# A change to a kernel

A Trainium2 kernel in raw Bass. Each change is traced through the code before it is run; then its result is given, and at the end why.

## The inputs

From the reference program:

~~~python
D_MODEL = 1024
BATCH = 1
SEQ = 256
DEPTH = 2
DEC_BATCH = 1
DEC_SEQ = 32
PAST_LEN = 256
CHUNK = 64
D_RNN = D_MODEL
RNN_BLOCKS = 16
RNN_BW = D_RNN // RNN_BLOCKS
CONV_W = 4
RG_C = 8.0
HEAD_DIM = 64
N_Q_HEADS = D_MODEL // HEAD_DIM
N_KV_HEADS = 2
GQA = N_Q_HEADS // N_KV_HEADS
WINDOW = 128
WIN_CHUNKS = WINDOW // CHUNK
ROPE_THETA = 10000.0
N_EXPERTS = 64
TOP_K = 8
N_GROUPS = 8
TOPK_GROUPS = 4
D_EXPERT = 256
D_SHARED = 256
ROUTED_SCALE = 2.5
MOE_BLOCK = 128
DN_ALPHA = (2 * DEPTH) ** 0.25
DN_BETA = (8 * DEPTH) ** -0.25
LN_EPS = 1e-5
Q_OFF = D_RNN
K_OFF = Q_OFF + N_Q_HEADS * HEAD_DIM
V_OFF = K_OFF + N_KV_HEADS * HEAD_DIM
GR_OFF = V_OFF + N_KV_HEADS * HEAD_DIM
GA_OFF = GR_OFF + D_MODEL
IN_COLS = GA_OFF + D_MODEL
kernel_name = 'hawk_swa_moe_streaming_step'
~~~

The reference program's inputs, by name, type and shape:

~~~text
x_prompt: float32 [1, 256, 1024]
x_sample: float32 [1, 32, 1024]
cache_k: float32 [2, 1, 128, 2, 64]
cache_v: float32 [2, 1, 128, 2, 64]
state_h: float32 [2, 1, 1024]
state_conv: float32 [2, 1, 3, 1024]
w_in: float32 [2, 1024, 4352]
conv_w: float32 [2, 4, 1024]
conv_b: float32 [2, 1024]
w_a: float32 [2, 16, 64, 64]
b_a: float32 [2, 1024]
w_x: float32 [2, 16, 64, 64]
b_x: float32 [2, 1024]
a_param: float32 [2, 1024]
sinks: float32 [2, 16]
w_br_rnn: float32 [2, 1024, 1024]
w_br_attn: float32 [2, 1024, 1024]
w_out: float32 [2, 1024, 1024]
ln1_g: float32 [2, 1024]
ln1_b: float32 [2, 1024]
w_router: float32 [2, 1024, 64]
e_bias: float32 [2, 64]
w1: float32 [2, 64, 1024, 256]
w3: float32 [2, 64, 1024, 256]
w2: float32 [2, 64, 256, 1024]
ws1: float32 [2, 1024, 256]
ws3: float32 [2, 1024, 256]
ws2: float32 [2, 256, 1024]
ln2_g: float32 [2, 1024]
ln2_b: float32 [2, 1024]
~~~

## The kernel

This version passes the check below. Parts that the changes do not touch are left out, as marked.

~~~python
from contextlib import ExitStack
import concourse.bass as bass
from concourse import mybir
F32 = mybir.dt.float32
F32R = mybir.dt.float32r
I32 = mybir.dt.int32
ALU = mybir.AluOpType
ACT = mybir.ActivationFunctionType
AX_X = mybir.AxisListType.X
P = 128
D = 1024
KC = D // P
TP, TS = 256, 32
T = TP + TS
TOK = [(0, 128), (128, 128), (256, 32)]
NT = len(TOK)
HD = 64
NQ = D // HD
NKV = 2
CONV_W = 4
RG_C = 8.0
NE, TOPK, NG, TOPG = 64, 8, 8, 4
EPG = NE // NG
DE = 256
ME = DE // P
ROUTED_SCALE = 2.5
SCALE = HD ** -0.5
WIN = 128
PAST = 256
CHUNK = 64
LN_EPS = 1e-5
Q_OFF, K_OFF = D, 2 * D
V_OFF = K_OFF + NKV * HD
GR_OFF = V_OFF + NKV * HD
GA_OFF = GR_OFF + D
CAP = 64
QUAD = 4
NQUAD = NE // QUAD
MAX_ROUNDS = -(-T // CAP)
XC = (CONV_W - 1) + TP + (CONV_W - 1) + TS
US = TP + (CONV_W - 1)
U = US + TS
V_CW, V_CB, V_BA, V_BX, V_AP, V_G1, V_B1, V_G2, V_B2, V_H0, V_CS = 0, 4, 5, 6, 7, 8, 9, 10, 11, 12, 13
NV = 16
CONSTS = dict(ident=P, upper=P, ones=P, mask=3 * P, cos=T, sin=T, iota=QUAD * CAP, pads=4, thr=MAX_ROUNDS - 1, valid=NT, blank=NT)
# ... lines 46 to 49 left out
NCONST = _n
BIG = 1.0e30
MARK = -3.0e38
Z_RNN, Z_Q, Z_K, Z_V, Z_LRU, Z_GATE, Z_OUT, Z_FILL1, Z_SH2, Z_FILL2, Z_N = 0, 8, 16, 17, 18, 34, 50, 58, 66, 74, 82
Z_HALF = Z_N // 2
Z_FIRST = KC // 2
PIECES = ([("in", 256 * j) for j in range(4)] + [("q", j) for j in range(4)] + [("in", K_OFF)]
# ... lines 57 to 59 left out
ND = len(PIECES)
D_IN, D_Q, D_KV, D_G, D_BR, D_OUT, D_ROUTER = 0, 4, 8, 9, 17, 25, 29
RING = 3
DMAS = {"q": 4, "br_attn": 2}
SLOT_INC = [sum(16 * DMAS.get(PIECES[d][0], 1) for d in range(s, ND, RING)) for s in range(RING)]
PARAM_DMAS = 2 * 17
CH = 145
FREE = 1
def piece_landed(L, d):
    return L * SLOT_INC[d % RING] + sum(16 * DMAS.get(PIECES[x][0], 1) for x in range(d % RING, d + 1, RING))
def z_count(L, i):
    return Z_FIRST + L * Z_HALF + i // 2
def build(nc, inp, out, depth, alpha):
    with ExitStack() as ctx:
        def sb(name, shape, dt=F32, scope=ctx):
            return scope.enter_context(nc.sbuf_tensor(name, shape, dt))
        def sem(name):
            return ctx.enter_context(nc.semaphore(name))
        ps = ctx.enter_context(nc.psum_tensor("ps", [P, 8, 512], F32))
        cst = sb("cst", [P, NCONST])
        C = {k: cst[:, C_AT[k]:C_AT[k] + w] for k, w in CONSTS.items()}
# ... lines 81 to 113 left out
        S = sb("S", [P, 2, 2, 3 * P], scope=s1)
# ... lines 115 to 130 left out
        uF, aF, gxF, glF = (f[:, 0:KC * U] for f in (B2f, B2f, B3f, B4f))
        s2 = ExitStack()
        xh = sb("xh", [P, NT, D], F32R, scope=s2)
        xl = sb("xl", [P, NT - 1, D], F32R, scope=s2)
        s2a = ExitStack()
        tok = sb("tok", [P, NT, D], scope=s2a)
        s2a.close()
        xg = sb("xg", [P, KC, QUAD * CAP], scope=s2)
        oh = sb("oh", [P, NT, QUAD * CAP], F32R, scope=s2)
        ohT = sb("ohT", [P, 2, T], F32R, scope=s2)
        sil = sb("sil", [P, DE], scope=s2)
        hid = sb("hid", [P, DE], scope=s2)
        hidT = sb("hidT", [P, ME, 2 * CAP], scope=s2)
        hs = sb("hs", [P, ME, T], scope=s2)
        s2b = ExitStack()
        rt = sb("rt", [P, NT, NE], scope=s2b)
        rt2 = sb("rt2", [P, NT, NE], scope=s2b)
        m8 = sb("m8", [P, NT, NG, 8], scope=s2b)
        gsp = sb("gsp", [P, NT, 12], scope=s2b)
        gs2 = sb("gs2", [P, NT, 12], scope=s2b)
        g8 = sb("g8", [P, NT, 8], scope=s2b)
        gm = sb("gm", [P, NT, NG], scope=s2b)
        t8 = sb("t8", [P, NT, 8], scope=s2b)
        sel = sb("sel", [P, NT, NE], scope=s2b)
        score = sb("score", [P, NT, NE], scope=s2b)
        tr = sb("tr", [P, NT, 8], scope=s2b)
        rs = sb("rs", [P, 8], scope=s2b)
        s2b.close()
        yh = sb("yh", [P, D], F32R, scope=s2)
        yl = sb("yl", [P, D], F32R, scope=s2)
        iota = sb("iota_w", [P, QUAD * CAP], scope=s2)
        gsl = sb("gsl", [P, 2], scope=s2)
        ffT = sb("ffT", [P, KC, T], scope=s2)
        s2.close()
        raw = B1f[:, 0:2 * depth * P].rearrange("p (k l c) -> p k l c", k=2, l=depth)
        consts_in = sem("consts_in")
        params_in = sem("params_in")
        x_in = sem("x_in")
        rows_ready = sem("rows_ready")
        rows_kept = sem("rows_kept")
        dense_in = [sem(f"dense_in{s}") for s in range(RING)]
        w13_in = [sem(f"w13_in{e}") for e in range(QUAD)]
# ... lines 173 to 196 left out
        out_kept = sem("out_kept")
        kv_stored = sem("kv_stored")
        states_stored = sem("states_stored")
        y_stored = sem("y_stored")
# ... lines 201 to 229 left out
        sh_ready = sem("sh_ready")
        sh_silu = sem("sh_silu")
# ... lines 232 to 235 left out
        w13_done = sem("w13_done")
        silu_done = sem("silu_done")
        hid_ready = sem("hid_ready")
        w2_done = sem("w2_done")
        hid_turned = sem("hid_turned")
        hidT_ready = sem("hidT_ready")
        yh_ready = sem("yh_ready")
        yl_ready = sem("yl_ready")
        ohT_full = sem("ohT_full")
        ohT_ready = sem("ohT_ready")
        c_full = sem("c_full")
        c_added = sem("c_added")
# ... lines 248 to 250 left out
        def carry_wait(eng):
            eng.sem_inc(wait_carried[eng.engine], 1)
        @block.sync
        def _(sp):
# ... lines 255 to 310 left out
            def load_w13(L, i, u):
                for e in (2 * u, 2 * u + 1):
                    at = L * NE + i * QUAD + e
                    for j, w in enumerate(("w1", "w3")):
                        src = inp[w].rearrange("l e (p k) c -> (l e) p (k c)", k=KC)[bass.ds(at, 1)]
                        sp.dma_start(experts[:, e, j, :], src.rearrange("o p x -> p (o x)")).then_inc(w13_in[e], 16)
            def load_w2(L, i, u):
                for e in (2 * u, 2 * u + 1):
                    at = L * NE + i * QUAD + e
                    src = inp["w2"].rearrange("l e (m p) c -> (l e) p m c", p=P)[bass.ds(at, 1)]
                    dst = experts[:, e, 2, :].rearrange("p (m c) -> p m c", m=ME)
                    sp.dma_start(dst, src.rearrange("o p m c -> p (o m) c")).then_inc(w2_in[e], 16)
            done = sp.alloc_register("quads_done")
            sp.reg_mov(done, 0)
            with sp.Fori(0, depth) as L:
                for d in range(RING):
                    load_piece(L, d)
                q0 = sp.snap(done)
                sp.wait_ge(w2_done, FREE + q0 * 4)
                for u in range(2):
                    load_w13(L, 0, u)
# ... lines 332 to 337 left out
                with sp.Fori(1, nr * NQUAD) as t:
                    for u in range(2):
                        sp.wait_ge(w13_done, FREE + (q0 + t) * 2 + (u - 1))
                        load_w13(L, t % NQUAD, u)
                        sp.wait_ge(w2_done, FREE + (q0 + t) * 4 + (2 * u - 2))
                        load_w2(L, t % NQUAD, u)
                sp.reg_add(done, done, nr * NQUAD)
        @block.gpsimd
        def _(pool):
            with pool.Fori(0, depth) as L:
# ... lines 348 to 359 left out
                rows = lambda o: o[bass.ds(L, 1)].rearrange("l b t g d -> (l b t) (g d)")
                pool.dma_start(rows(out["v_prompt"]), v[:, 1, :]).then_inc(kv_stored, 16)
                pool.dma_start(rows(out["v_sample"]), v[0:TS, 2, :]).then_inc(kv_stored, 16)
                pool.wait_ge(out_kept, 2 * L + 1)
                carry_wait(pool)
                pool.dma_start(rows(out["k_prompt"]), k_rows[:, 0, :]).then_inc(kv_stored, 16)
                pool.dma_start(rows(out["k_sample"]), k_rows[0:TS, 1, :]).then_inc(kv_stored, 16)
                pool.wait_ge(out_kept, 2 * L + 2)
                carry_wait(pool)
# ... lines 369 to 373 left out
                pool.dma_start(crow(out["conv_sample"]), st_rows[5 * KC:8 * KC, :]).then_inc(states_stored, 16)
                pool.wait_ge(kv_stored, (L + 1) * 64)
                pool.wait_ge(states_stored, (L + 1) * 64)
            pool.wait_ge(y_rows, 2 * NT)
# ... lines 378 to 382 left out
        def _(pe):
            mm, transpose = nc.tensor.matmul, nc.tensor.transpose
            def bank_of(L, i):
                pe.wait_ge(z_free[i % 2], z_count(L, i))
                return ps[:, i % 2, :]
            def over_features(bank, d, col, rhs, n):
                w = dense[:, d % RING, :].rearrange("p (k c) -> p k c", k=KC)
                for k in range(KC):
                    last = mm(bank[:, 0:n], w[:, k, col:col + P], rhs(k), start=k == 0, stop=k == KC - 1)
                return last
            def piece(L, d):
                pe.wait_ge(dense_in[d % RING], piece_landed(L, d))
            def fill_xT(wait):
                for c in range(KC):
                    wait(c)
                    for t, (at, n) in enumerate(TOK):
                        last = transpose(ps[:, c % 2, at:at + n], tok[0:n, t, c * P:c * P + P], ident[0:n, 0:n])
                    last.then_inc(z_ready[c % 2], 1)
            def to_tokens(src):
                for t, (at, n) in enumerate(TOK):
                    for h in range(2):
                        for c in range(4):
                            last = transpose(ps[0:n, 2 + 2 * t + h, c * P:c * P + P], src[:, 4 * h + c, at:at + n], ident)
                        last.then_inc(tok_ps, 1)
            for s in (w13_done, w2_done, c_full, ohT_full):
                pe.sem_inc(s, FREE)
            pe.wait_ge(consts_in, 16)
            pe.wait_ge(params_in, PARAM_DMAS * 16)
            for l in range(depth):
                transpose(ps[:, 2, l * P:l * P + P], raw[:, 0, l, :], ident)
                last = transpose(ps[:, 3, l * P:l * P + P], raw[:, 1, l, :], ident)
            last.then_inc(rows_ready, 1)
            pe.wait_ge(x_in, 32)
            fill_xT(lambda c: pe.wait_ge(z_free[c % 2], c // 2) if c >= 2 else None)
            pe.wait_ge(rows_kept, 2)
            done = pe.alloc_register("quads_done")
            pe.reg_mov(done, 0)
            with pe.Fori(0, depth) as L:
                xk = lambda k: xT[:, k, :]
# ... lines 422 to 437 left out
                for t, (at, n) in enumerate(TOK):
                    for k in range(KC):
                        last = mm(bank[0:n, t * P:t * P + P], xT[:, k, at:at + n], w[:, k, P:2 * P], start=k == 0, stop=k == KC - 1)
                last.then_inc(z_ready[Z_V % 2], 1)
                pe.wait_ge(wax_in, (L + 1) * 64)
                for c in range(KC):
                    pe.wait_ge(u_ready, L * KC + c + 1)
                    for j in range(2):
                        bank = bank_of(L, Z_LRU + 2 * c + j)
                        mm(bank[:, 0:U], wax[:, j, c, :], u_[:, c, :], start=True, stop=True).then_inc(z_ready[j], 1)
                pe.wait_ge(q_ready, L * (KC + 1) + KC + 1)
                transpose(ps[:, 7, 0:P], kT[:, TP - WIN:TP], ident)
# ... lines 450 to 540 left out
                for t, (at, n) in enumerate(TOK):
                    for k in range(KC):
                        last = mm(ps[0:n, 2, t * NE:t * NE + NE], xT[:, k, at:at + n], w[:, k, :], start=k == 0, stop=k == KC - 1)
                last.then_inc(logits, 1)
                for j in range(2):
                    piece(L, D_ROUTER + 1 + j)
                    for m in range(ME):
                        last = over_features(ps[:, 4 + 2 * j + m, :], D_ROUTER + 1 + j, m * P, xk, T)
                    last.then_inc(sh_ready, 1)
                pe.wait_ge(sel_ready, L + 1)
                for t in range(NT):
                    o = ps[:, 3, t * NE:t * NE + NE]
                    for x in range(t):
                        mm(o, C["ones"], sel[:, x, :], start=x == 0, stop=False)
                    mm(o, C["upper"], sel[:, t, :], start=t == 0, stop=True)
                for t in range(NT):
                    last = mm(ps[:, 3, NT * NE:(NT + 1) * NE], C["ones"], sel[:, t, :], start=t == 0, stop=t == NT - 1)
                last.then_inc(ranks, 1)
                d = D_ROUTER + 3
                piece(L, d)
                pe.wait_ge(sh_hid, (L + 1) * 2)
                w = dense[:, d % RING, :].rearrange("p (m c) -> p m c", m=ME)
                for c in range(KC):
                    bank = bank_of(L, Z_SH2 + c)
                    for m in range(ME):
                        last = mm(bank[:, 0:T], w[:, m, c * P:c * P + P], hs[:, m, :], start=m == 0, stop=m == ME - 1)
                    last.then_inc(z_ready[c % 2], 1)
                def gather(n):
                    pe.wait_ge(oh_ready, n + 1)
                    for j in range(4):
                        if j >= 2:
                            pe.wait_ge(xg_kept, n * 4 + (j - 1))
                        for k in (2 * j, 2 * j + 1):
                            o = ps[:, j % 2, k % 2 * 256:k % 2 * 256 + 256]
                            x = slice(k * P, k * P + P)
                            if k == 0:
                                pe.wait_ge(xh_ready, (L + 1) * NT)
                                pe.wait_ge(xl_ready, (L + 1) * NT)
                            for t in range(NT - 1):
                                mm(o, xh[:, t, x], oh[:, t, :], start=t == 0, stop=False)
                                mm(o, xl[:, t, x], oh[:, t, :], start=False, stop=False)
                            last = mm(o, xh[0:2 * TS, NT - 1, x], oh[0:2 * TS, NT - 1, :], start=False, stop=True)
                        last.then_inc(xg_full, 1)
                def up(n, u):
                    pe.wait_ge(xg_kept, n * 4 + 4)
                    pe.wait_ge(hidT_ready, FREE + n * 2 + u)
                    for e in (2 * u, 2 * u + 1):
                        pe.wait_ge(w13_in[e], (n + 1) * 32)
                    for k in range(KC):
                        for e in (2 * u, 2 * u + 1):
                            last = mm(ps[e % 2 * CAP:(e % 2 + 1) * CAP, 2, :], xg[:, k, e * CAP:e * CAP + CAP],
                                      experts[:, e, 0:2, k * DE:k * DE + DE], start=k == 0, stop=k == KC - 1)
                    last.then_inc(w13_done, 1)
                def turn(n, u):
                    pe.wait_ge(hid_ready, FREE + n * 2 + u + 1)
                    for m in range(ME):
                        last = transpose(ps[:, 2, m * P:m * P + P], hid[:, m * P:m * P + P], ident)
                    last.then_inc(hid_turned, 1)
                def down(n, u):
                    pe.wait_ge(hidT_ready, FREE + n * 2 + u + 1)
                    pe.wait_ge(yl_ready, FREE + (n * 2 + u) * 2)
                    for e in (2 * u, 2 * u + 1):
                        pe.wait_ge(w2_in[e], (n + 1) * 16)
                    for b in range(2):
                        for m in range(ME):
                            for e in (2 * u, 2 * u + 1):
                                last = mm(ps[e % 2 * CAP:(e % 2 + 1) * CAP, 3 + b, :], hidT[:, m, e % 2 * CAP:(e % 2 + 1) * CAP],
                                          experts[:, e, 2, m * D + b * 512:m * D + b * 512 + 512], start=m == 0, stop=m == ME - 1)
                        last.then_inc(w2_done, 1)
                def slots_to_tokens(n, i, u):
                    pe.wait_ge(ohT_ready, FREE + n * 2 + u)
                    o = oh[:, :, u * P:u * P + P].bitcast(F32)
                    for t, (at, r) in enumerate(TOK):
                        transpose(ps[:, 7, at:at + r], o[0:r, t, :], ident[0:r, 0:r])
                    for t in range(NT):
                        g = gate[:, t, bass.ds(i * QUAD + 2 * u, 2)]
                        last = mm(ps[:, 7, T:T + 2], o[:, t, :], g, start=t == 0, stop=t == NT - 1)
                    last.then_inc(ohT_full, 1)
                def combine(n, u):
                    p = n * 2 + u
                    pe.wait_ge(ohT_ready, FREE + p + 1)
                    pe.wait_ge(yl_ready, FREE + p * 2 + 2)
                    for c in range(KC):
                        pe.wait_ge(c_added, FREE + p * KC + max(c - 1, 0))
                        o = ps[:, 5 + c % 2, 0:T]
                        mm(o, yh[:, c * P:c * P + P], ohT[:, u, :], start=True, stop=False)
                        mm(o, yl[:, c * P:c * P + P], ohT[:, u, :], start=False, stop=True).then_inc(c_full, 1)
                def quad(n, i, first=False, last=False):
                    up(n, 0)
                    if not first:
                        combine(n - 1, 1)
                    turn(n, 0)
                    slots_to_tokens(n, i, 1)
                    down(n, 0)
                    up(n, 1)
                    combine(n, 0)
                    turn(n, 1)
                    if not last:
                        gather(n + 1)
                        slots_to_tokens(n + 1, i + 1, 0)
                    down(n, 1)
                for b in range(2):
                    pe.wait_ge(z_free[b], z_count(L, Z_SH2 + KC))
                pe.wait_ge(rounds_set, L + 1)
                carry_wait(pe)
                nr = pe.value_load(rounds[0:1, 0:1], min_val=1, max_val=MAX_ROUNDS)
                with pe.Fori(0, nr) as r:
                    q = pe.snap(done)
                    gather(q)
                    slots_to_tokens(q, 0, 0)
                    quad(q, 0, first=True)
                    with pe.Fori(1, NQUAD - 1) as i:
                        quad(q + i, i)
                    quad(q + (NQUAD - 1), NQUAD - 1, last=True)
                    combine(q + (NQUAD - 1), 1)
                    pe.reg_add(done, done, NQUAD)
                pe.wait_ge(c_added, FREE + pe.snap(done) * (2 * KC))
                to_tokens(ffT)
                pe.wait_ge(tok_act, (2 * L + 2) * NT)
                pe.wait_ge(tok_dve, (2 * L + 2) * NT)
                fill_xT(lambda c: bank_of(L, Z_FILL2 + c))
            for b in range(2):
                pe.wait_ge(z_free[b], Z_FIRST + depth * Z_HALF)
            to_tokens(xT)
        @block.scalar
        def _(act):
            activation = nc.scalar.activation
            act.sem_inc(hidT_ready, FREE)
            def rows_of(w, at, n, l):
                act.dma_start(raw[at * KC:(at + n) * KC, 0, l, :], w).then_inc(params_in, 16)
# ... lines 671 to 684 left out
            def z_item(L, i):
                act.wait_ge(z_ready[i % 2], z_count(L, i) + 1)
                return ps[:, i % 2, :]
            for c in range(0, KC, 2):
                act.wait_ge(z_ready[0], c // 2 + 1)
                activation(xT[:, c, :], ps[:, 0, 0:T], ACT.Copy).then_inc(z_free[0], 1)
            def norm_rows(L, k):
                for t, (at, n) in enumerate(TOK):
                    act.wait_ge(var_ready, (2 * L + k) * NT + (t + 1))
                    activation(mv[0:n, t, 1:2], mv[0:n, t, 1:2], ACT.Sqrt).then_inc(dev_ready, 1)
                for t, (at, n) in enumerate(TOK):
                    act.wait_ge(norm_set, (2 * L + k) * NT + (t + 1))
                    activation(tok[0:n, t, 512:D], ps[0:n, 3 + 2 * t, :], ACT.Identity, bias=mv[0:n, t, 0:1],
                               scale=mv[0:n, t, 1:2]).then_inc(tok_act, 1)
            def norm_back(L, g, b, first):
                for c in range(0, KC, 2):
                    bank = z_item(L, first + c)
                    activation(xT[:, c, :], bank[:, 0:T], ACT.Identity, bias=prm[:, b * KC + c:b * KC + c + 1],
                               scale=prm[:, g * KC + c:g * KC + c + 1]).then_inc(z_free[0], 1)
            done = act.alloc_register("quads_done")
            act.reg_mov(done, 0)
            with act.Fori(0, depth) as L:
                act.wait_ge(neg_abs, L + 1)
                activation(small[:, 0:KC], small[:, 0:KC], ACT.Exp).then_inc(exp_abs, 1)
                act.wait_ge(rows_kept, 2)
                for m in range(KC):
                    bank = z_item(L, Z_RNN + m)
                    activation(B1[:, m, CONV_W - 1:CONV_W - 1 + TP], bank[:, 0:TP], ACT.Copy)
                    activation(B1[:, m, XC - TS:XC], bank[:, TP:T], ACT.Copy).then_inc(z_free[m % 2], 1)
                bank = z_item(L, Z_V)
                activation(v[:, 0:2, :], bank[:, 0:2 * P].rearrange("p (t c) -> p t c", t=2), ACT.Copy)
                activation(v[0:TS, 2, :], bank[0:TS, 2 * P:3 * P], ACT.Copy).then_inc(z_free[Z_V % 2], 1)
                act.wait_ge(layer_prm, L + 1)
                for c in range(KC):
# ... lines 719 to 724 left out
                for c in range(KC):
                    activation(a_[:, c, :], gl_[:, c, :], ACT.Exp, scale=c8[:, 0, c:c + 1]).then_inc(act_own, 1)
                act.wait_ge(act_own, (L + 1) * KC)
                for c in range(KC):
                    activation(gl_[:, c, :], gl_[:, c, :], ACT.Tanh, scale=c8[:, 1, c:c + 1]).then_inc(a_and_t, 1)
                act.wait_ge(s_max, L * (KC + 1) + 1)
                for h in range(2):
                    for a in range(2):
                        x = 2 * h + a
                        activation(S[:, 0, h, a * 160:a * 160 + 160], ps[:, 2 + h, a * 160:a * 160 + 160], ACT.Exp,
                                   bias=ats[:, 0, 1, x:x + 1], scale=SCALE, accum_out=ats[:, 0, 2, x:x + 1])
                activation(ats[:, 0, 4, :], ats[:, 0, 3, :], ACT.Exp).then_inc(s_exp, 1)
                act.wait_ge(s_pT, L * (KC + 1) + 1)
                ptc = PTa[:, 0, :, :].rearrange("p h x -> p (h x)")
                ptn = PTa[0:TS, 1, :, :].rearrange("p h x -> p (h x)")
                for h in range(2):
                    activation(ptc[:, h * 256:h * 256 + 256], ps[:, 4 + h, 0:256], ACT.Copy)
                    last = activation(ptn[:, h * 256:h * 256 + 256], ps[0:TS, 4 + h, 256:512], ACT.Copy)
                last.then_inc(s_pT_kept, 1)
                act.wait_ge(m2_ready, (L + 1) * KC)
                activation(glF, glF, ACT.Sqrt).then_inc(mult_ready, 1)
                act.wait_ge(xc_used, L + 1)
                for c in range(KC):
# ... lines 748 to 750 left out
                    for b, (lo, hi) in enumerate(((0, TP), (TP, TP + P))):
                        for h in range(2):
                            x = 2 * b + h
                            activation(S[:, w, h, lo:hi], S[:, w, h, lo:hi], ACT.Exp, bias=ats[:, w, 1, x:x + 1],
                                       scale=SCALE, accum_out=ats[:, w, 2, x:x + 1])
                    activation(ats[:, w, 4, :], ats[:, w, 3, :], ACT.Exp).then_inc(s_exp, 1)
                    if c == KC // 2:
                        act.wait_ge(h_scan, L + 1)
                        activation(hT[:, :, 0:TP], gl_[:, :, 0:TP], ACT.Copy)
                        activation(hT[:, :, TP:T], gl_[:, :, US:U], ACT.Copy).then_inc(h_ready, 1)
                    for m in (2 * c, 2 * c + 1):
                        bank = z_item(L, Z_GATE + m)
                        dst = gr_s[:, m, :] if m < KC else ga_s[:, m - KC, :]
                        activation(dst, bank[:, 0:T], ACT.Sigmoid).then_inc(z_free[m % 2], 1)
                    act.wait_ge(s_pT, n + 1)
                    act.wait_ge(s_o, L * (KC + 1) + max(c, 1))
                    activation(PTa[:, w, 0, :], ps[:, 4, 0:3 * P], ACT.Copy)
                    activation(PTa[:, w, 1, :], ps[:, 5, 0:3 * P], ACT.Copy).then_inc(s_pT_kept, 1)
                norm_rows(L, 0)
                for t, (at, n) in enumerate(TOK):
                    act.wait_ge(tok_act, (2 * L) * NT + (t + 1))
                    act.wait_ge(tok_dve, (2 * L) * NT + (t + 1))
                    activation(xh[0:n, t, :].rearrange("p (k f) -> p f k", k=KC),
                               tok[0:n, t, :].rearrange("p (f k) -> p f k", k=KC), ACT.Copy).then_inc(xh_ready, 1)
                norm_back(L, V_G1, V_B1, Z_FILL1)
                act.wait_ge(logits, L + 1)
                act.wait_ge(score_clear, L + 1)
                activation(score[:, 0:2, :], ps[:, 2, 0:2 * NE].rearrange("p (t e) -> p t e", t=2), ACT.Sigmoid)
                activation(score[0:TS, 2, :], ps[0:TS, 2, 2 * NE:3 * NE], ACT.Sigmoid).then_inc(score_ready, 1)
                act.wait_ge(sh_ready, L * 2 + 1)
                for m in range(ME):
                    activation(hs[:, m, :], ps[:, 4 + m, 0:T], ACT.Silu).then_inc(sh_silu, 1)
                def keep_gathered(n):
                    act.wait_ge(w13_done, FREE + n * 2)
                    for j in range(4):
                        act.wait_ge(xg_full, n * 4 + (j + 1))
                        for k in (2 * j, 2 * j + 1):
                            last = activation(xg[:, k, :], ps[:, j % 2, k % 2 * 256:k % 2 * 256 + 256], ACT.Identity,
                                              bias=gperm[:, 1, k:k + 1], scale=gperm[:, 0, k:k + 1])
                        last.then_inc(xg_kept, 1)
                def silu(n, u):
                    p = n * 2 + u
                    act.wait_ge(w13_done, FREE + p + 1)
                    act.wait_ge(hid_ready, FREE + p)
                    activation(sil[:, :], ps[:, 2, 0:DE], ACT.Silu).then_inc(silu_done, 1)
                def keep_hidden(n, u):
                    p = n * 2 + u
                    act.wait_ge(w2_done, FREE + p * 2)
                    act.wait_ge(hid_turned, p + 1)
                    activation(hidT[:, :, :].rearrange("p m s -> p (m s)"), ps[:, 2, 0:ME * P], ACT.Copy).then_inc(hidT_ready, 1)
                def high_part(n, u):
                    p = n * 2 + u
                    act.wait_ge(c_full, FREE + p * KC)
                    for b in range(2):
                        act.wait_ge(w2_done, FREE + p * 2 + (b + 1))
                        activation(yh[:, 512 * b:512 * b + 512], ps[:, 3 + b, :], ACT.Copy).then_inc(yh_ready, 1)
                def quad(n, last=False):
                    silu(n, 0)
                    keep_hidden(n, 0)
                    high_part(n, 0)
                    silu(n, 1)
                    keep_hidden(n, 1)
                    if not last:
                        keep_gathered(n + 1)
                    high_part(n, 1)
                act.wait_ge(rounds_set, L + 1)
                carry_wait(act)
                nr = act.value_load(rounds[0:1, 0:1], min_val=1, max_val=MAX_ROUNDS)
                with act.Fori(0, nr) as r:
                    q = act.snap(done)
                    keep_gathered(q)
                    with act.Fori(0, NQUAD - 1) as i:
                        quad(q + i)
                    quad(q + (NQUAD - 1), last=True)
                    act.reg_add(done, done, NQUAD)
                norm_rows(L, 1)
                norm_back(L, V_G2, V_B2, Z_FILL2)
            for t, (at, n) in enumerate(TOK):
                act.wait_ge(tok_ps, (2 * depth + 0) * 2 * NT + 2 * t + 2)
                activation(tok[0:n, t, 512:D], ps[0:n, 3 + 2 * t, :], ACT.Copy).then_inc(y_rows, 1)
        @block.vector
        def _(dve):
            V = nc.vector
            steps = [0]
            before = [0]
            def link(ins, plain=False):
                steps[0] += 1
                ins.then_inc(own, 1)
                dve.wait_ge(own, before[0] + steps[0])
                if plain:
                    carry_wait(dve)
            def z_item(L, i):
                dve.wait_ge(z_ready[i % 2], z_count(L, i) + 1)
                return ps[:, i % 2, :]
            for s in (hid_ready, yl_ready, ohT_ready, c_added):
                dve.sem_inc(s, FREE)
            dve.wait_ge(rows_ready, 1)
            V.tensor_copy(prm_all[:, :, :], ps[:, 2, 0:depth * P].rearrange("p (l c) -> p l c", l=depth)).then_inc(rows_kept, 1)
# ... lines 849 to 873 left out
            def norm_back(L, g, b, first):
                for c in range(1, KC, 2):
                    bank = z_item(L, first + c)
                    V.tensor_scalar(xT[:, c, :], bank[:, 0:T], prm[:, g * KC + c:g * KC + c + 1],
                                    prm[:, b * KC + c:b * KC + c + 1], ALU.mult, ALU.add).then_inc(z_free[1], 1)
            done = dve.alloc_register("quads_done")
            dve.reg_mov(done, 0)
            with dve.Fori(0, depth) as L:
# ... lines 882 to 949 left out
                def soften(w, sinks, n):
                    m, nm, dif = ats[:, w, 0, :], ats[:, w, 1, :], ats[:, w, 3, :]
                    link(V.scalar_tensor_tensor(m, m, SCALE, sinks, ALU.mult, ALU.max))
                    link(V.tensor_scalar(nm, m, -1.0, None, ALU.mult))
                    V.tensor_tensor(dif, sinks, nm, ALU.add).then_inc(s_max, 1)
                def normalise(w, parts, n):
                    dve.wait_ge(s_exp, n)
                    den, rd = ats[:, w, 2, :], ats[:, w, 0, :]
                    link(V.tensor_tensor(den, den, ats[:, w, 4, :], ALU.add))
                    link(V.reciprocal(rd, den))
                    for x, s in enumerate(parts):
                        last = V.tensor_scalar(s, s, rd[:, x:x + 1], None, ALU.mult)
                    last.then_inc(s_norm, 1)
# ... lines 963 to 989 left out
                for c in range(KC):
                    n = L * (KC + 1) + c + 1
                    w = c % 2
                    dve.wait_ge(s_scores, n + 1)
                    dve.wait_ge(s_pT, L * (KC + 1) + max(c, 1))
                    for h in range(2):
                        last = V.tensor_tensor(S[:, w, h, :], ps[:, 2 + h, 0:3 * P], C["mask"], ALU.add)
# ... lines 997 to 1029 left out
                norm_back(L, V_G1, V_B1, Z_FILL1)
                dve.wait_ge(kv_stored, (L + 1) * 64)
                b3 = lambda x, k: x.rearrange("p (o k) -> p o k", o=1).to_broadcast((P, NT, k))
                V.tensor_copy(gsp[:, :, 8:12], b3(C["pads"], 4))
# ... lines 1034 to 1054 left out
                for t in range(NT):
                    last = V.max(t8[:, t, :], rt[:, t, :])
                link(last, plain=True)
                for t in range(NT):
                    last = V.match_replace(rt2[:, t, :], t8[:, t, :], rt[:, t, :], MARK)
# ... lines 1060 to 1068 left out
                dve.wait_ge(sh_ready, L * 2 + 2)
                for m in range(ME):
                    dve.wait_ge(sh_silu, L * ME + m + 1)
                    V.tensor_tensor(hs[:, m, :], ps[:, 6 + m, 0:T], hs[:, m, :], ALU.mult).then_inc(sh_hid, 1)
                rb = rs[:, 0:NT].rearrange("p (t o) -> p t o", o=1).to_broadcast((P, NT, NE))
                V.scalar_tensor_tensor(gate[:, :, :], gate[:, :, :], ROUTED_SCALE, rb, ALU.mult, ALU.mult).then_inc(gate_ready, 1)
# ... lines 1075 to 1078 left out
                V.tensor_copy(rank[TS:2 * TS, NT - 1, :], rank[0:TS, NT - 1, :])
                link(V.tensor_reduce(rs[:, 4:5], ps[:, 3, NT * NE:(NT + 1) * NE], AX_X, ALU.max))
                link(V.tensor_scalar(rt[:, 0, 0:MAX_ROUNDS - 1], C["thr"], rs[:, 4:5], None, ALU.is_lt))
                link(V.tensor_reduce(rs[:, 5:6], rt[:, 0, 0:MAX_ROUNDS - 1], AX_X, ALU.add))
# ... lines 1083 to 1089 left out
                for b in range(2):
                    dve.wait_ge(z_free[b], z_count(L, Z_SH2 + KC))
                def one_hot(n, i):
                    dve.wait_ge(ohT_full, FREE + n * 2)
                    shape = (P, NT, QUAD, CAP)
                    a = iota[:, :].rearrange("p (o e s) -> p o e s", o=1, e=QUAD).to_broadcast(shape)
                    b = rank[:, :, bass.ds(i * QUAD, QUAD)].rearrange("p t (e o) -> p t e o", o=1).to_broadcast(shape)
                    V.tensor_tensor(oh[:, :, :].rearrange("p t (e s) -> p t e s", e=QUAD), a, b, ALU.is_equal)\
                        .then_inc(oh_ready, 1)
                def hidden(n, u):
                    p = n * 2 + u
                    dve.wait_ge(silu_done, p + 1)
                    dve.wait_ge(ohT_ready, FREE + p + 1)
                    V.scalar_tensor_tensor(hid[:, :], ps[:, 2, DE:2 * DE], gsl[:, u:u + 1], sil[:, :], ALU.mult, ALU.mult)\
                        .then_inc(hid_ready, 1)
                def keep_turned(n, u):
                    dve.wait_ge(ohT_full, FREE + n * 2 + (u + 1))
                    V.tensor_copy(gsl[0:CAP, u:u + 1], ps[0:CAP, 7, T:T + 1])
                    V.tensor_copy(gsl[CAP:P, u:u + 1], ps[CAP:P, 7, T + 1:T + 2])
                    V.tensor_copy(ohT[:, u, :], ps[:, 7, 0:T]).then_inc(ohT_ready, 1)
                def low_part(n, u):
                    p = n * 2 + u
                    for b in range(2):
                        dve.wait_ge(yh_ready, p * 2 + (b + 1))
                        x = slice(512 * b, 512 * b + 512)
                        V.tensor_tensor(yl[:, x], ps[:, 3 + b, :], yh[:, x].bitcast(F32), ALU.subtract).then_inc(yl_ready, 1)
                def add_output(n, u):
                    p = n * 2 + u
                    dve.wait_ge(c_added, FREE + p * KC)
                    for c in range(KC):
                        dve.wait_ge(c_full, FREE + p * KC + (c + 1))
                        V.tensor_tensor(ffT[:, c, :], ps[:, 5 + c % 2, 0:T], ffT[:, c, :], ALU.add).then_inc(c_added, 1)
                def quad(n, i, first=False, last=False):
                    hidden(n, 0)
                    if not first:
                        add_output(n - 1, 1)
                    keep_turned(n, 1)
                    if not last:
                        one_hot(n + 1, i + 1)
                    low_part(n, 0)
                    hidden(n, 1)
                    add_output(n, 0)
                    if not last:
                        keep_turned(n + 1, 0)
                    low_part(n, 1)
                carry_wait(dve)
                nr = dve.value_load(rounds[0:1, 0:1], min_val=1, max_val=MAX_ROUNDS)
                with dve.Fori(0, nr) as r:
                    q = dve.snap(done)
                    one_hot(q, 0)
                    keep_turned(q, 0)
                    quad(q, 0, first=True)
                    with dve.Fori(1, NQUAD - 1) as i:
                        quad(q + i, i)
                    quad(q + (NQUAD - 1), NQUAD - 1, last=True)
                    add_output(q + (NQUAD - 1), 1)
                    V.tensor_scalar(iota[:, :], iota[:, :], float(CAP), None, ALU.add).then_inc(next_round, NQUAD)
                    dve.wait_ge(next_round, q + NQUAD)
                    dve.reg_add(done, done, NQUAD)
                stats(L, 1)
                norm_back(L, V_G2, V_B2, Z_FILL2)
            assert steps[0] == CH, steps[0]
            for t, (at, n) in enumerate(TOK):
                dve.wait_ge(tok_ps, 2 * depth * 2 * NT + 2 * t + 1)
                V.tensor_copy(tok[0:n, t, 0:512], ps[0:n, 2 + 2 * t, :]).then_inc(y_rows, 1)
def _constants():
    import numpy as np
    f = np.float32
# ... lines 1158 to 1180 left out
def kernel(**inputs):
# ... lines 1182 to 1186 left out
    depth = arrays["w_in"].shape[0]
    nc = bacc.Bacc("TRN2", target_bir_lowering=False, num_devices=1)
    inp = {k: nc.dram_tensor("in_" + k, a.shape, mybir.dt.from_np(a.dtype), kind="ExternalInput").ap() for k, a in arrays.items()}
    kv = lambda t: (depth, 1, t, NKV, HD)
# ... lines 1191 to 1193 left out
    out = {k: nc.dram_tensor("out_" + k, s, F32, kind="ExternalOutput").ap() for k, s in shapes.items()}
# ... lines 1195 to 1198 left out
~~~

## The check

Each version is built for the chip and then run in the instruction-level simulator with its race detector on. The run must end, and the outputs must be finite and agree with the reference within bounds. A version can fail by a data race, a semaphore race, a deadlock, NaN or inf, wrong values, a read of memory that it has not written, or a refusal by the build. The simulator fills memory that was never written with NaN and refuses most reads of bytes that still belong to an earlier tile. The race detector takes semaphore waits and drains, with what follows from them, as order. Queue order serves between TensorE's matmuls and transposes, except in the row-tile case below; on another engine it does not order a compute instruction's write after an earlier compute instruction's read, whatever the distance. It also counts as data races, when nothing orders them, two engines on one PSUM bank and 32-partition quadrant, reads included; two matmuls from different row tiles of one tiling mode into one bank and quadrant; and two Pool instructions in which different Q7 cores both read or both write the same 16 partitions, the cores being counted from each operand's start partition. A wait on an engine's compute instruction covers its earlier compute instructions. Most reads of SBUF or PSUM bytes last written under another tensor's name are refused, padding included.

## Change 1, to the kernel above

~~~diff
--- before.py
+++ after.py
@@ -141,7 +141,6 @@
         sil = sb("sil", [P, DE], scope=s2)
         hid = sb("hid", [P, DE], scope=s2)
         hidT = sb("hidT", [P, ME, 2 * CAP], scope=s2)
-        hs = sb("hs", [P, ME, T], scope=s2)
         s2b = ExitStack()
         rt = sb("rt", [P, NT, NE], scope=s2b)
         rt2 = sb("rt2", [P, NT, NE], scope=s2b)
@@ -155,9 +154,10 @@
         score = sb("score", [P, NT, NE], scope=s2b)
         tr = sb("tr", [P, NT, 8], scope=s2b)
         rs = sb("rs", [P, 8], scope=s2b)
+        hs = sb("hs", [P, ME, T], scope=s2b)
         s2b.close()
-        yh = sb("yh", [P, D], F32R, scope=s2)
-        yl = sb("yl", [P, D], F32R, scope=s2)
+        yh = sb("yh", [P, 2, D], F32R, scope=s2)
+        yl = sb("yl", [P, 2, D], F32R, scope=s2)
         iota = sb("iota_w", [P, QUAD * CAP], scope=s2)
         gsl = sb("gsl", [P, 2], scope=s2)
         ffT = sb("ffT", [P, KC, T], scope=s2)
@@ -404,7 +404,7 @@
                         for c in range(4):
                             last = transpose(ps[0:n, 2 + 2 * t + h, c * P:c * P + P], src[:, 4 * h + c, at:at + n], ident)
                         last.then_inc(tok_ps, 1)
-            for s in (w13_done, w2_done, c_full, ohT_full):
+            for s in (w13_done, w2_done, c_full, ohT_full, hid_turned):
                 pe.sem_inc(s, FREE)
             pe.wait_ge(consts_in, 16)
             pe.wait_ge(params_in, PARAM_DMAS * 16)
@@ -565,9 +565,9 @@
                     for m in range(ME):
                         last = mm(bank[:, 0:T], w[:, m, c * P:c * P + P], hs[:, m, :], start=m == 0, stop=m == ME - 1)
                     last.then_inc(z_ready[c % 2], 1)
-                def gather(n):
+                def gather(n, js=range(4)):
                     pe.wait_ge(oh_ready, n + 1)
-                    for j in range(4):
+                    for j in js:
                         if j >= 2:
                             pe.wait_ge(xg_kept, n * 4 + (j - 1))
                         for k in (2 * j, 2 * j + 1):
@@ -616,28 +616,30 @@
                         g = gate[:, t, bass.ds(i * QUAD + 2 * u, 2)]
                         last = mm(ps[:, 7, T:T + 2], o[:, t, :], g, start=t == 0, stop=t == NT - 1)
                     last.then_inc(ohT_full, 1)
-                def combine(n, u):
-                    p = n * 2 + u
-                    pe.wait_ge(ohT_ready, FREE + p + 1)
-                    pe.wait_ge(yl_ready, FREE + p * 2 + 2)
+                def combine(n):
+                    pe.wait_ge(ohT_ready, FREE + n * 2 + 2)
+                    pe.wait_ge(yl_ready, FREE + n * 4 + 4)
                     for c in range(KC):
-                        pe.wait_ge(c_added, FREE + p * KC + max(c - 1, 0))
+                        pe.wait_ge(c_added, FREE + n * KC + max(c - 1, 0))
                         o = ps[:, 5 + c % 2, 0:T]
-                        mm(o, yh[:, c * P:c * P + P], ohT[:, u, :], start=True, stop=False)
-                        mm(o, yl[:, c * P:c * P + P], ohT[:, u, :], start=False, stop=True).then_inc(c_full, 1)
+                        for u in range(2):
+                            mm(o, yh[:, u, c * P:c * P + P], ohT[:, u, :], start=u == 0, stop=False)
+                            last = mm(o, yl[:, u, c * P:c * P + P], ohT[:, u, :], start=False, stop=u == 1)
+                        last.then_inc(c_full, 1)
                 def quad(n, i, first=False, last=False):
                     up(n, 0)
                     if not first:
-                        combine(n - 1, 1)
+                        combine(n - 1)
+                    slots_to_tokens(n, i, 0)
                     turn(n, 0)
                     slots_to_tokens(n, i, 1)
                     down(n, 0)
                     up(n, 1)
-                    combine(n, 0)
+                    if not last:
+                        gather(n + 1, range(2))
                     turn(n, 1)
                     if not last:
-                        gather(n + 1)
-                        slots_to_tokens(n + 1, i + 1, 0)
+                        gather(n + 1, range(2, 4))
                     down(n, 1)
                 for b in range(2):
                     pe.wait_ge(z_free[b], z_count(L, Z_SH2 + KC))
@@ -647,14 +649,13 @@
                 with pe.Fori(0, nr) as r:
                     q = pe.snap(done)
                     gather(q)
-                    slots_to_tokens(q, 0, 0)
                     quad(q, 0, first=True)
                     with pe.Fori(1, NQUAD - 1) as i:
                         quad(q + i, i)
                     quad(q + (NQUAD - 1), NQUAD - 1, last=True)
-                    combine(q + (NQUAD - 1), 1)
+                    combine(q + (NQUAD - 1))
                     pe.reg_add(done, done, NQUAD)
-                pe.wait_ge(c_added, FREE + pe.snap(done) * (2 * KC))
+                pe.wait_ge(c_added, FREE + pe.snap(done) * KC)
                 to_tokens(ffT)
                 pe.wait_ge(tok_act, (2 * L + 2) * NT)
                 pe.wait_ge(tok_dve, (2 * L + 2) * NT)
@@ -777,12 +778,13 @@
                 act.wait_ge(score_clear, L + 1)
                 activation(score[:, 0:2, :], ps[:, 2, 0:2 * NE].rearrange("p (t e) -> p t e", t=2), ACT.Sigmoid)
                 activation(score[0:TS, 2, :], ps[0:TS, 2, 2 * NE:3 * NE], ACT.Sigmoid).then_inc(score_ready, 1)
+                act.wait_ge(kv_stored, (L + 1) * 64)
                 act.wait_ge(sh_ready, L * 2 + 1)
                 for m in range(ME):
                     activation(hs[:, m, :], ps[:, 4 + m, 0:T], ACT.Silu).then_inc(sh_silu, 1)
-                def keep_gathered(n):
+                def keep_gathered(n, js=range(4)):
                     act.wait_ge(w13_done, FREE + n * 2)
-                    for j in range(4):
+                    for j in js:
                         act.wait_ge(xg_full, n * 4 + (j + 1))
                         for k in (2 * j, 2 * j + 1):
                             last = activation(xg[:, k, :], ps[:, j % 2, k % 2 * 256:k % 2 * 256 + 256], ACT.Identity,
@@ -796,22 +798,26 @@
                 def keep_hidden(n, u):
                     p = n * 2 + u
                     act.wait_ge(w2_done, FREE + p * 2)
-                    act.wait_ge(hid_turned, p + 1)
+                    act.wait_ge(hid_turned, FREE + p + 1)
                     activation(hidT[:, :, :].rearrange("p m s -> p (m s)"), ps[:, 2, 0:ME * P], ACT.Copy).then_inc(hidT_ready, 1)
                 def high_part(n, u):
                     p = n * 2 + u
-                    act.wait_ge(c_full, FREE + p * KC)
+                    act.wait_ge(ohT_ready, FREE + p + 1)
+                    act.wait_ge(c_full, FREE + n * KC)
                     for b in range(2):
                         act.wait_ge(w2_done, FREE + p * 2 + (b + 1))
-                        activation(yh[:, 512 * b:512 * b + 512], ps[:, 3 + b, :], ACT.Copy).then_inc(yh_ready, 1)
+                        activation(yh[:, u, 512 * b:512 * b + 512], ps[:, 3 + b, :], ACT.Identity, scale=gsl[:, u:u + 1])\
+                            .then_inc(yh_ready, 1)
                 def quad(n, last=False):
                     silu(n, 0)
                     keep_hidden(n, 0)
                     high_part(n, 0)
                     silu(n, 1)
+                    if not last:
+                        keep_gathered(n + 1, range(2))
                     keep_hidden(n, 1)
                     if not last:
-                        keep_gathered(n + 1)
+                        keep_gathered(n + 1, range(2, 4))
                     high_part(n, 1)
                 act.wait_ge(rounds_set, L + 1)
                 carry_wait(act)
@@ -1099,9 +1105,8 @@
                 def hidden(n, u):
                     p = n * 2 + u
                     dve.wait_ge(silu_done, p + 1)
-                    dve.wait_ge(ohT_ready, FREE + p + 1)
-                    V.scalar_tensor_tensor(hid[:, :], ps[:, 2, DE:2 * DE], gsl[:, u:u + 1], sil[:, :], ALU.mult, ALU.mult)\
-                        .then_inc(hid_ready, 1)
+                    dve.wait_ge(hid_turned, FREE + p)
+                    V.tensor_tensor(hid[:, :], ps[:, 2, DE:2 * DE], sil[:, :], ALU.mult).then_inc(hid_ready, 1)
                 def keep_turned(n, u):
                     dve.wait_ge(ohT_full, FREE + n * 2 + (u + 1))
                     V.tensor_copy(gsl[0:CAP, u:u + 1], ps[0:CAP, 7, T:T + 1])
@@ -1112,37 +1117,34 @@
                     for b in range(2):
                         dve.wait_ge(yh_ready, p * 2 + (b + 1))
                         x = slice(512 * b, 512 * b + 512)
-                        V.tensor_tensor(yl[:, x], ps[:, 3 + b, :], yh[:, x].bitcast(F32), ALU.subtract).then_inc(yl_ready, 1)
-                def add_output(n, u):
-                    p = n * 2 + u
-                    dve.wait_ge(c_added, FREE + p * KC)
+                        V.scalar_tensor_tensor(yl[:, u, x], ps[:, 3 + b, :], gsl[:, u:u + 1], yh[:, u, x].bitcast(F32),
+                                               ALU.mult, ALU.subtract).then_inc(yl_ready, 1)
+                def add_output(n):
+                    dve.wait_ge(c_added, FREE + n * KC)
                     for c in range(KC):
-                        dve.wait_ge(c_full, FREE + p * KC + (c + 1))
+                        dve.wait_ge(c_full, FREE + n * KC + (c + 1))
                         V.tensor_tensor(ffT[:, c, :], ps[:, 5 + c % 2, 0:T], ffT[:, c, :], ALU.add).then_inc(c_added, 1)
                 def quad(n, i, first=False, last=False):
                     hidden(n, 0)
                     if not first:
-                        add_output(n - 1, 1)
+                        add_output(n - 1)
+                    keep_turned(n, 0)
                     keep_turned(n, 1)
                     if not last:
                         one_hot(n + 1, i + 1)
                     low_part(n, 0)
                     hidden(n, 1)
-                    add_output(n, 0)
-                    if not last:
-                        keep_turned(n + 1, 0)
                     low_part(n, 1)
                 carry_wait(dve)
                 nr = dve.value_load(rounds[0:1, 0:1], min_val=1, max_val=MAX_ROUNDS)
                 with dve.Fori(0, nr) as r:
                     q = dve.snap(done)
                     one_hot(q, 0)
-                    keep_turned(q, 0)
                     quad(q, 0, first=True)
                     with dve.Fori(1, NQUAD - 1) as i:
                         quad(q + i, i)
                     quad(q + (NQUAD - 1), NQUAD - 1, last=True)
-                    add_output(q + (NQUAD - 1), 1)
+                    add_output(q + (NQUAD - 1))
                     V.tensor_scalar(iota[:, :], iota[:, :], float(CAP), None, ALU.add).then_inc(next_round, NQUAD)
                     dve.wait_ge(next_round, q + NQUAD)
                     dve.reg_add(done, done, NQUAD)
~~~

### Trace

1. The hunks, in order.
 - `hs` moves from `s2` to the end of `s2b`. `yh` and `yl` become `[P, 2, D]`.
 - `hid_turned` joins the semaphores that PE raises by `FREE`.
 - `gather` takes `js` (banks 0 and 1).
 - `combine(n)` sums both halves `u` in banks 5 and 6, with `c_full` up once per chunk. PE `quad` is reordered: `slots_to_tokens(n, i, 0)` (bank 7) moves into it and `gather` is split around `turn(n, 1)`.
 - The PE round prologue and tail change, and the final `c_added` count is `done * KC`.
 - ACT gains a `kv_stored` wait before `hs`. `keep_gathered` is split. `high_part` scales by `gsl` and waits `ohT_ready`.
 - DVE `hidden` drops `gsl` and waits `hid_turned`. `low_part` multiplies by `gsl`. `add_output(n)` and `quad` follow suit.

2. Layout. Let H be the old start of `hs`. The old `hs` took 2*288*4 = 2304 bytes. The `s2b` tensors take 5*768 + 2*144 + 4*96 + 32 = 4544. Old union, by these bare sizes: H to H+6848. New union, likewise: `rt` from H, `hs` from H+4544 to H+6848, the same end. `yh` now spans H to H+8192, `yl` to H+16384, then `iota` 1024, `gsl` 8 and `ffT` 9216. Growth past the old end is 8192 - 2304 = 5888 bytes. The total cannot be formed, because lines 81 to 130 are left out.

3. Does `yh` overwrite `hs` too early? `hs` is read last by the PE matmuls of Z_SH2. The first `yh` write waits `w2_done` FREE+1, raised by a PE matmul issued after them, so it is covered. In layer 1 ACT writes `hs` after `sh_ready`, a PE increment later than the last `combine`. That `combine` waited `yl_ready`, which covers DVE's reads of `yh`. All of `hs` is written under its own name before use, and so is all of `yh`: u=0,1 times b=0,1 is four 512-column writes.

4. Could `hs` or the shifted `rt` hit a pending store of `v` or `k_rows`? DVE waits `kv_stored` (L+1)*64 before it writes `gsp` and `rt`, and ACT now has `act.wait_ge(kv_stored, (L + 1) * 64)` itself. Four stores per layer give 64. The placement of `st_rows` and `wax` against the shifted `ffT` lies in left-out lines, so nothing is concluded there.

5. `hid_turned`. PE starts it at 1, and `turn(n,u)` makes it FREE+2n+u+1. For n=0: `hidden(0,0)` waits 1, `keep_hidden(0,0)` waits 2, `hidden(0,1)` waits 2. Since `hid` is read by `turn(p-1)`, `hidden(p)` waiting FREE+p is the needed order. For n=15, u=1, p=31: `hidden` waits 32, reached by turn p=30. All increments come from PE, so no foreign increment can meet the wait.

6. The removed `ohT_ready` wait in `hidden` protected the `gsl` read, which is gone there; `hid` is guarded by step 5. Bank 2: `hidden` waits `silu_done`, so ACT has left the bank. `turn` waits `hid_ready`, and `up(n,1)` waits `hidT_ready` FREE+2n+1. No overlap in bank 2.

7. `gsl` is now read by ACT and DVE. Is DVE's same-engine read-after-write ordered? The Trainium skill's page "VectorE: DVE Perf Modes" says a just-written `[P,1]` scalar is read stale without a semaphore. Here `low_part(n,u)` waits `yh_ready`. That is raised by `high_part(n,u)`, which waited `ohT_ready` FREE+2n+u+1, raised by the last copy of `keep_turned(n,u)` after both `gsl` copies. The chain closes it.

8. Overwrite of `gsl` and `ohT`: `keep_turned(n,0)` waits `ohT_full` FREE+2n+1, from `slots_to_tokens(n,i,0)`, issued on PE after `combine(n-1)`. That combine waited `yl_ready` FREE+4n, so `low_part(n-1,1)`, and through `yh_ready` `high_part(n-1,1)`, had read `gsl`. Its own `ohT` reads precede on PE. In a later round with `first=True`, `combine(q-1)` was issued at the previous round's end, so the same holds.

9. Bank 7: `slots_to_tokens(n,i,0)` waits FREE+2n, which `keep_turned(n-1,1)` raised. The u=1 call waits FREE+2n+1, from `keep_turned(n,0)`. PE and DVE alternate. `one_hot(n+1)` waits `ohT_full` FREE+2n+2, after both calls and after `gather(n)` have read `oh`.

10. `yh` and `yl` reuse. `high_part(n,u)` waits `c_full` FREE+8n. For n=1 that is 9: one FREE plus eight chunks of `combine(0)`, its last reads. `low_part` follows through `yh_ready`. `combine(n)` waits `yl_ready` FREE+4n+4, all four halves. Banks 3 and 4: `down(n,0)` waits FREE+4n and `down(n,1)` FREE+4n+2, matching two increments per `low_part`.

11. Banks 5 and 6: c=0 and c=1 wait `c_added` FREE+8n, c=2 waits +1, c=7 waits +6. Chunk c-2 has left its bank each time. Only the first of four matmuls has `start`, and the last increments. The final wait is FREE+done*8, matching eight per quad.

12. Deadlock, middle trip n=5. PE: `up(5,0)`, `combine(4)` (needs `low_part(4,1)`, which ends DVE's quad 4), `slots` u=0, `turn` (DVE's `hidden(5,0)` is first in its quad), `slots` u=1 (needs `keep_turned(5,0)`, which follows `add_output(4)`), `down(5,0)`, `up(5,1)`, `gather(6)` j=0,1 (needs `one_hot(6)`, which needs only slots u=1), `turn(5,1)`. That turn needs `hidden(5,1)` after `low_part(5,0)`, fed by ACT's `high_part(5,0)`, whose needs are already issued. ACT then runs `silu(5,1)` and keeps j=0,1. PE's j=2 waits `xg_kept` 25, supplied. ACT `keep_hidden(5,1)` waits `hid_turned`, raised before PE's j=2, and `down(5,1)` follows. No cycle.

13. First and last trips. n=0 skips `combine`, and `high_part(0,0)` waits `c_full` 1, the FREE. At n=15 no gather or keep is called on either side, and `combine(15)` pairs with `add_output(15)`. SP's loads wait `w13_done` and `w2_done`, whose counts and order are unchanged.

14. Gathers: does j=0 of n+1 meet a read of bank 0? `up(n,0)` waited `xg_kept` 4n+4, so banks 0 and 1 were drained. `xg` is rewritten only after `w13_done` FREE+2n+2, the last `up` read.

15. Arithmetic and legality. Slots are on partitions in both `hid` and banks 3 and 4, so scaling rows by `gsl` commutes with w2. `yl` = ps*`gsl` - `yh` is the remainder of the same product. The operation has one PSUM tensor and an SBUF scalar and tensor, written as F32R. ACT already takes a `[P,1]` scale elsewhere. Nothing overflows, and empty slots get gate 0.

16. After `combine(15)`, `to_tokens(ffT)` uses banks 2 to 7. Its predecessors are drained by `hidT_ready`, `yl_ready`, `ohT_ready` and `c_added`. `steps` counts only `link` calls and none changed, so `CH` stands.

17. Weighing. No fault was met in the printed lines. The riskiest new access is the `gsl` read in `low_part`, closed by `act.wait_ge(ohT_ready, FREE + p + 1)` through `yh_ready`. What remains is the 5888-byte growth and the unseen neighbours of the shifted `ffT`. The forecast is a pass.

Verdict before the run: it passes the check (chance of passing: 83 in 100).

### Result

The version passed the check.

## Why change 1 passed

A near version failed with a data race:

~~~text
RaceCondition: Single-core race (core 0)
WRITE(hs) without proper synchronization with prior op READ(v) that updates kv_stored to 32, but this WRITE only waited on kv_stored >= 0. The prior op is SDMA packets on SWDGE queue 0 (qPoolDynamic) engines 0,1,2,3,4,5,6,7,8,9,10,11,12,13,14,15 (#5 on engine 0).
Prior Instruction I-523 :  PL DMACopy out=[dt.float32@out_v_sample_set:R[Pool_tmp_521][[128, 32], [1, 128]], R64[Pool_bcreg1_lo:Pool_bcreg1_hi]] in=[dt.float32@v_set+256:[[384, 32], [1, 128]], R64[Pool_bcreg1_lo:Pool_bcreg1_hi]] queue=qPoolDynamic mode=Copy oob_is_err=True cce_op=AluOpType.bypass single_packet=False ant_dge_precooked=False  update:S[kv_stored]+=16
[cut]
~~~

From that version to this one:

~~~diff
--- before.py
+++ after.py
@@ -779,4 +779,5 @@
                 activation(score[:, 0:2, :], ps[:, 2, 0:2 * NE].rearrange("p (t e) -> p t e", t=2), ACT.Sigmoid)
                 activation(score[0:TS, 2, :], ps[0:TS, 2, 2 * NE:3 * NE], ACT.Sigmoid).then_inc(score_ready, 1)
+                act.wait_ge(kv_stored, (L + 1) * 64)
                 act.wait_ge(sh_ready, L * 2 + 1)
                 for m in range(ME):
~~~

`hs` could most easily have broken. The first two hunks move it from `s2`, just ahead of `s2b`, to the end of `s2b`: by the printed shapes it starts about 4544 bytes later, on bytes that formerly held router scratch. In the passing kernel, DVE ran `dve.wait_ge(kv_stored, (L + 1) * 64)` before `V.tensor_copy(gsp[:, :, 8:12], b3(C["pads"], 4))`. ACT now writes there through `activation(hs[:, m, :], ps[:, 4 + m, 0:T], ACT.Silu)`, and DVE's wait does not hold ACT back.

The near version lacks only `act.wait_ge(kv_stored, (L + 1) * 64)`. Its message names the pair: WRITE(hs) against READ(v) by the `out_v_sample` store, with `kv_stored` waited on only to 0, though that store brings it to 32. So `hs` overlaps `v`, and the `score_clear` wait did not cover the store.

Four Pool stores of 16 each give 64 per layer, so the added wait covers every store of `v` and `k_rows`.

The rule comes from the message and from the skill's DMA page: only the full count shows that a DMA is finished. Before the move, `hs` likely lay clear of `v`; the placement of `v` is not printed.

On a chip. No chip run of this version is shown, and a pass in the simulator leaves that open.

The trace in hindsight. The forecast was right. Step 4 decided it: it named the pending stores, quoted ACT's new wait and counted four stores to 64. Step 2's sums of the bare sizes recount correctly: 4544 bytes of scratch, `hs` from H+4544 to H+6848, growth 5888. The choice of `v` as a possible neighbour in step 4 was a guess from unprinted placement; the near version's message confirms that overlap. The pass settles the doubts of steps 2 and 4 about total space, `st_rows`, `wax` and the shifted `ffT`, as far as the check goes.

To carry over. When a buffer moves onto bytes formerly written by another engine, check that its new first writer waits, itself or through a later increment of an engine that has waited, to the full DMA count, for stores still reading those bytes; the former writer's wait alone does not cover it.
